# A change to a kernel

A Trainium2 kernel in Tile for eight cores. Each change is traced through the code before it is run; then its result is given, and at the end why.

## The inputs

From the reference program:

~~~python
D_MODEL = 1024
BATCH = 1
SEQ = 1024
DEPTH = 1
N_BRANCH = 3
A_WIDTH = D_MODEL
A_GROUPS = 4
A_CHUNK = 128
B_HEADS = 8
B_HEAD_DIM = 64
B_WIDTH = B_HEADS * B_HEAD_DIM
Q_BLOCK = 128
C_HEADS = 8
C_HEAD_DIM = 64
C_WIDTH = C_HEADS * C_HEAD_DIM
C_DECAY_LORA = 64
C_AAA_LORA = 64
C_MV_LORA = 32
C_GATE_LORA = 128
C_GN_EPS = 64e-5
D_FF = ((8 * D_MODEL // 3 + 255) // 256) * 256
A_COLS = 2 * A_WIDTH
B_COLS = 3 * B_WIDTH + B_HEADS
C_COLS = 3 * C_WIDTH + C_DECAY_LORA + C_AAA_LORA + C_GATE_LORA
G_COLS = N_BRANCH * D_MODEL
IN_COLS = A_COLS + B_COLS + C_COLS + G_COLS
IN_SPLITS = (A_COLS, A_COLS + B_COLS, A_COLS + B_COLS + C_COLS)
B_SPLITS = (B_WIDTH, 2 * B_WIDTH, 3 * B_WIDTH)
C_SPLITS = (C_WIDTH, 2 * C_WIDTH, 3 * C_WIDTH, 3 * C_WIDTH + C_DECAY_LORA,
            3 * C_WIDTH + C_DECAY_LORA + C_AAA_LORA)
NORM_EPS = 1e-6
LN_EPS = 1e-5
kernel_name = 'hybrid_gated_gmlp_fox_rwkv7'
_first_inputs = setup_float32
_narrow_inputs = setup_float32
~~~

The reference program's inputs, by name, type and shape, before any split over the cores:

~~~text
x: bfloat16 [1, 1024, 1024]
norm_mix: bfloat16 [1, 1024]
w_in: bfloat16 [1, 1024, 8456]
gate_bias: bfloat16 [1, 3, 1024]
a_ln_g: bfloat16 [1, 1024]
a_ln_b: bfloat16 [1, 1024]
a_w_s: bfloat16 [1, 4, 128, 128]
a_b_s: bfloat16 [1, 4, 128]
b_f_bias: bfloat16 [1, 8]
c_mu: bfloat16 [1, 1792]
c_w0: bfloat16 [1, 512]
c_w_up: bfloat16 [1, 64, 512]
c_a0: bfloat16 [1, 512]
c_a_up: bfloat16 [1, 64, 512]
c_g_up: bfloat16 [1, 128, 512]
c_k_k: bfloat16 [1, 512]
c_k_a: bfloat16 [1, 512]
c_r_k: bfloat16 [1, 8, 64]
c_lnx_g: bfloat16 [1, 512]
c_lnx_b: bfloat16 [1, 512]
c_v0: bfloat16 [0, 512]
c_v_down: bfloat16 [0, 512, 32]
c_v_up: bfloat16 [0, 32, 512]
p_a: bfloat16 [1, 1024, 1024]
p_b: bfloat16 [1, 512, 1024]
p_c: bfloat16 [1, 512, 1024]
w_out: bfloat16 [1, 1024, 1024]
norm_ffn: bfloat16 [1, 1024]
w_gate_up: bfloat16 [1, 1024, 5632]
w_down: bfloat16 [1, 2816, 1024]
norm_final: bfloat16 [1024]
~~~

## The kernel

This version passes the check below. Parts that the changes do not touch are left out, as marked.

~~~python
import contextlib
import numpy as np
import ml_dtypes
import concourse.bass as bass
from concourse import mybir
BF = mybir.dt.bfloat16
F32 = mybir.dt.float32
AF = mybir.ActivationFunctionType
ALU = mybir.AluOpType
AX = ("core_a", "core_b", "hbm")
GRP = [list(range(8))]
B0, C0, G0 = 2048, 3592, 5384
# ... lines 13 to 45 left out
    return np.concatenate(arrs, axis=1).astype(ml_dtypes.bfloat16), off
def kernel(tc, ins, outs):
    nc = tc.nc
    V, S, G, T, DQ = nc.vector, nc.scalar, nc.gpsimd, nc.tensor, nc.sync
# ... lines 50 to 52 left out
    SYNC = mybir.DependencyInfo(mybir.DependencyClass.Sync, mybir.DependencyReason.DATA)
    def act(out, in_, f, **kw):
        return S.activation(out, in_, f, **kw)
    def after(a, b):
        tc.add_manual_dep(a.ins, b.ins.name, NOSYNC, reason="table order")
    with contextlib.ExitStack() as es:
# ... lines 59 to 62 left out
        p1 = s1.enter_context(tc.sbuf_pool(name="p1", bufs=1))
        s0 = es.enter_context(contextlib.ExitStack())
        p0 = s0.enter_context(tc.sbuf_pool(name="p0", bufs=1, side="right"))
        pid = DQ.partition_id()
        def bank(dt=F32, tag="cr"):
            return ps.tile([128, 512 if dt == F32 else 1024], dt, tag=tag, name=tag, bufs={"cr": 3, "sb": 2, "fl": 1, "nt": 2}[tag])
        def fbank(dt=F32):
            return bank(dt, "fl")
        def nbank(dt=F32):
            return bank(dt, "nt")
        C = cp.tile([128, tab.shape[1]], BF, name="ctab_s")
        def cst(k):
            o, n = off[k]
            return C[:, o:o + n]
# ... lines 77 to 79 left out
        rx_u = cp.tile([128, 8, 128], BF, name="rx_u")
        rx_v = cp.tile([128, 8, 128], BF, name="rx_v")
        rx_g = cp.tile([128, 8, 384], BF, name="rx_g")
        rx_yb = cp.tile([128, 8, 64], BF, name="rx_yb")
        rx_yc = cp.tile([64, 8, 128], BF, name="rx_yc")
        asT = cp.tile([128, 512], BF, name="asT")
        vec = cp.tile([128, 40], F32, name="vec")
        vom = cp.tile([128, 40], F32, name="vom")
        vhf = cp.tile([128, 40], F32, name="vhf")
        sc = cp.tile([128, 8], F32, name="sc")
        up = cp.tile([128, 8, 128], BF, name="up")
        vp = cp.tile([128, 8, 128], BF, name="vp")
        gp = cp.tile([128, 8, 384], BF, name="gp", tag="gp")
        payb = cp.tile([128, 8, 64], BF, name="payb")
        payc = cp.tile([64, 1024], BF, name="payc")
        xT = p0.tile([128, 8, 1024], BF, name="xT")
        Wlo = p0.tile([128, 8, 256], BF, name="Wlo")
        WF = p0.tile([128, 8, 1], BF, name="WF")
        W5 = p0.tile([128, 8, 320], BF, name="W5")
        WU = p0.tile([128, 8, 704], BF, name="WU")
        wup = p1.tile([128, 64], BF, name="wup")
        gupw = p1.tile([128, 64], BF, name="gupw")
        stg = p1.tile([40, 128], BF, name="stg")
        fbt = p1.tile([1, 1], BF, name="fbt")
        bsr = p1.tile([1, 512], BF, name="bsr")
        win = ins["w_in"][0].rearrange("(k p) n -> p k n", p=128)
        x = ins["x"][0]
        DQ.dma_start(out=C[:, 0:128], in_=tabd[:, 0:128])
        stga = p1.tile([10, 128], BF, name="stga")
        DQ.dma_start(out=stga[0:8, :], in_=ins["norm_mix"][0].rearrange("(k p) -> k p", p=128))
        DQ.dma_start(out=stga[8:10, :], in_=ins["c_mu"][0, 1536:1792].rearrange("(k p) -> k p", p=128))
        xtags = ["ar", "bmat", "kmat", "R1", "WZ"]
        xin = []
        for i in range(8):
            xin.append(p1.tile([128, 1024], BF, tag=xtags[i % 5], name="xin"))
        for i in range(4):
            DQ.dma_start(out=xin[i][:], in_=x[i * 128:(i + 1) * 128, :])
        DQ.dma_start(out=xo[:], in_=x[bass.ds(pid * 128, 128), :])
        for i in range(4, 8):
            xl = DQ.dma_start(out=xin[i][:], in_=x[i * 128:(i + 1) * 128, :])
        after(DQ.dma_start(out=Wlo[:], in_=win[:, :, C0 + 1536:C0 + 1792]), xl)
        for j, o in enumerate((C0 + 512, C0, C0 + 1024, B0, B0 + 512)):
            DQ.dma_start(out=W5[:, :, j * 64:(j + 1) * 64], in_=win[:, :, bass.ds(pid * 64 + o, 64)])
            if j == 1:
                cmu3 = ins["c_mu"][0, 0:1536].rearrange("(r j) -> r j", r=3)[:, bass.ds(pid * 64, 64)]
                DQ.dma_start(out=stg[7:10, :].rearrange("o (a j) -> o a j", a=2), in_=cmu3[:, None, :].to_broadcast([3, 2, 64]))
                DQ.dma_start(out=stg[10:13, :], in_=ins["gate_bias"][0].rearrange("b (k p) -> (b k) p", p=128)[bass.ds(pid * 3, 3), :])
                DQ.dma_start(out=WF[:], in_=win[:, :, bass.ds(pid + (B0 + 1536), 1)])
                DQ.dma_start(out=wup[0:64, :], in_=ins["c_w_up"][0])
                DQ.dma_start(out=wup[64:128, :], in_=ins["c_a_up"][0])
        DQ.dma_start(out=C[:, 128:], in_=tabd[:, 128:])
# ... lines 131 to 139 stand in the diff
        V.memset(sc[:, 2:3], 0.5 * float(np.log(65536.0)))
        V.memset(sc[:, 3:4], -0.5)
        V.memset(sc[:, 4:5], 1.0)
        eps6, epsg, kkb, mhalf, one1 = (sc[:, i:i + 1] for i in range(5))
        def rpow(dst, src, eps):
            G.tensor_scalar(out=dst, in0=src, scalar1=eps, scalar2=None, op0=ALU.add)
            G.tensor_tensor(out=dst, in0=dst, in1=mhalf, op=ALU.pow)
        for j, k in enumerate(("c_k_k", "c_w0", "c_a0", "c_k_a", "c_lnx_g", "c_lnx_b")):
            G.dma_start(out=stg[j:1 + j, :].rearrange("o (a j) -> o a j", a=2), in_=ins[k][0:1, None, :].to_broadcast([1, 2, 64]))
        G.dma_start(out=stg[6:7, :].rearrange("o (a j) -> o a j", a=2), in_=ins["c_r_k"][0][0:1, None, :].to_broadcast([1, 2, 64]))
        G.dma_start(out=stg[13:21, :], in_=ins["norm_ffn"][0].rearrange("(k p) -> k p", p=128))
        G.dma_start(out=fbt[:], in_=ins["b_f_bias"][0:1, :])
        G.dma_start(out=bsr[:], in_=ins["a_b_s"][0].rearrange("g t -> (g t)")[None, :])
        gm = cp.tile([128, 8], F32, name="gm")
        vn_ = ["kk", "w0", "a0", "ka", "lxg", "lxb", "rk", "mur", "muk", "muv"]
        ix = {n: 10 + i for i, n in enumerate(vn_)}
        def vc(n, t=vec):
            return t[:, ix[n]:ix[n] + 1]
        gffn = vec[:, 23:31]
        def sl(h):
            return slice(64 * h, 64 * h + 64)
        def cs(g):
            return slice(64 * g, 64 * g + 64)
        def v3(t, b=64):
            return t[:].rearrange("p (a b) -> p a b", b=b)
# ... lines 165 to 176 left out
            j = p1.tile([128, 1024], BF, tag="prT", name="sqa", bufs=2)
            act(j[:], xs[i][:], AF.Square, accum_out=ssx[:, i:i + 1])
        def sq_v(i):
            j = p1.tile([128, 1024], BF, tag="pr", name="sqv", bufs=2)
# ... lines 181 to 184 left out
        def scale(i, e=None):
# ... lines 186 to 194 left out
        def evac(h, k, e):
            src = pts[h][k // 2][:, (k % 2) * 512:(k % 2) * 512 + 512]
            dst = xT[:, k, h * 512:h * 512 + 512]
# ... lines 198 to 201 left out
        def hs_mm(j):
            p = bank()
            for k in range(8):
                for h in range(2):
                    T.matmul(p[sl(h), :], W5[:, k, j * 64:(j + 1) * 64], xT[:, k, h * 512:h * 512 + 512], start=(k == 0), stop=(k == 7))
            return p
        def hs_a(t, p, mu):
            act(t[:], p[:], AF.Copy, scale=vc(mu, vom))
        def hs_v(t, p, mu):
            V.scalar_tensor_tensor(out=t[:, 1:512], in0=p[:, 0:511], scalar=vc(mu), in1=t[:, 1:512], op0=ALU.mult, op1=ALU.add)
            V.scalar_tensor_tensor(out=t[64:128, 0:1], in0=p[0:64, 511:512], scalar=vc(mu)[0:64, :], in1=t[64:128, 0:1], op0=ALU.mult, op1=ALU.add)
        kT, rT, vT = t1("kT"), t1("rT"), t1("vT")
        kks, kkr, kkT = t1("kks"), t1("kkr"), t1("kkT")
        kn8 = p1.tile([128, 8], F32, name="kn8")
        rn8 = p1.tile([128, 8], BF, name="rn8")
# ... lines 217 to 220 left out
        fn = p1.tile([128, 8], F32, name="fn")
        fw = p1.tile([128, 40], F32, name="fw")
        fx = p1.tile([128, 8], F32, name="fx")
# ... lines 224 to 226 left out
        lop = p1.tile([128, 2, 129], BF, name="lop")
        lall = p1.tile([128, 8, 258], BF, name="lall", tag="lall")
        qa = p1.tile([128, 1024], BF, name="qa")
        ka = p1.tile([128, 1024], BF, name="ka")
        la4 = lall[:].rearrange("p r (a b) -> p r a b", a=2)
        l1, l2 = la4[:, :, 0, 0:128], la4[:, :, 1, 0:128]
        G.memset(qa[64:67, :], 1.0)
        mupf = p1.tile([128, 256], F32, name="mupf")
# ... lines 235 to 242 left out
        bulk = []
        def ld_bulk(out, in_):
            d = DQ.dma_start(out=out, in_=in_)
            prev = bulk[0] if len(bulk) < 4 else bulk[-3]
            tc.add_manual_dep(d.ins, prev.ins.name, SYNC, reason="few loads in flight")
            bulk.append(d)
        def a2a(dst, src):
            with tc.collective(replica_groups=GRP, shared_outs=[dst], sems=1) as cc:
                (recv,) = cc.sems
                cc.remote_dma_broadcast_einops(dst, src, remote_sem=recv, rearrange="R p S f -> S p R f")
                cc.wait_inc(recv, 16, acquire=[dst])
        def m4(n):
            return cst(n)[:, None, :].to_broadcast([128, 4, 128])
        def mh(n):
            return cst(n)[:, None, :].to_broadcast([128, 4, 64])
        def cA(s):
            return slice(256 * s, 256 * s + 256)
        def gA(s):
            return slice(4 * s, 4 * s + 4)
        ET = mybir.EngineType
        wgu = ins["w_gate_up"][0].rearrange("(k p) n -> p k n", p=128)
        gus = []
        def load_gu(j, pool, tag):
            t = pool.tile([128, 8, 2, 512], BF, name="gu", tag=tag)
            w = 512 if j < 5 else 256
            for s_ in range(2):
                for k in range(0, 8, 4):
# ... lines 270 to 275 stand in the diff
        for i in range(6):
            T.matmul(pwm[:], wm[:, 0:128], wm[:], start=True, stop=True)
        pva = bank(BF)
        T.transpose(pva[:, 0:10], stga[:, :], idt[0:10, 0:10])
        for i in range(8):
            T.matmul(pwm[:], wm[:, 0:128], wm[:], start=True, stop=True)
        V.tensor_copy(vec[:, 0:10], pva[:, 0:10])
        V.tensor_scalar(out=vom[:, 8:10], in0=vec[:, 8:10], scalar1=-1.0, scalar2=1.0, op0=ALU.mult, op1=ALU.add)
        V.tensor_scalar(out=gm[:], in0=vec[:, 0:8], scalar1=32.0, scalar2=None, op0=ALU.mult)
# ... lines 285 to 288 left out
        scale(0)
        scale(1)
# ... lines 291 to 307 left out
        scale(4)
        scale(5)
        scale(6)
        pt = bank(BF, "sb")
        for k in range(8):
            T.transpose(pt[:, k * 128:(k + 1) * 128], xh[4][:, k * 128:(k + 1) * 128], idt)
        sq_a(8)
        trans(5, 1, 0)
        trans(6, 1, 1)
# ... lines 317 to 323 stand in the diff
        scale(7)
        scale(8)
        pl_ = bank(F32, "sb")
        for i in range(2):
            for k in range(8):
                T.matmul(pl_[:, i * 128:(i + 1) * 128], Wlo[:, k, i * 128:(i + 1) * 128], xoT[:, k, :], start=(k == 0), stop=(k == 7))
        trans(7, 1, 2)
        trans(8, 1, 3)
# ... lines 332 to 523 stand in the diff
        for t_, n_, o_, m_ in ((pa_w, "p_a", 0, 8), (pbc_w, "p_b", 0, 4), (pbc_w, "p_c", 4, 4), (wo_w, "w_out", 0, 8)):
            for k in range(0, m_, 2):
                ld_bulk(t_[:, o_ + k:o_ + k + 2, :], ins[n_][0].rearrange("(k p) n -> p k n", p=128)[:, k:k + 2, :])
        lng = cp.tile([128, 1024], BF, name="lng")
        lnb = cp.tile([128, 1024], BF, name="lnb")
        nfin = cp.tile([128, 1024], BF, name="nfin")
        ld_bulk(lng[:], ins["a_ln_g"][0:1, :].to_broadcast([128, 1024]))
        ld_bulk(lnb[:], ins["a_ln_b"][0:1, :].to_broadcast([128, 1024]))
        ld_bulk(nfin[:], ins["norm_final"][None, :].to_broadcast([128, 1024]))
        l1v = lall[:].rearrange("p (h s q) c -> p h s q c", h=2, s=2)[:, :, :, :, 0:128]
        pa_, pw = fbank(), bank(F32, "sb")
        for h in range(2):
            T.matmul(pa_[sl(h), :], wup[64:128, :], l1[64:128, 4 * h:4 * h + 4, :], start=True, stop=True)
        for s in range(2):
# ... lines 538 to 562 stand in the diff
            for h in range(2):
                T.matmul(pk[sl(h), c * 128:(c + 1) * 128], rn8[:, 2 * c + h:2 * c + h + 1].to_broadcast([128, 64]), idt, start=True, stop=True)
        pv_ = hs_mm(2)
        for s in range(2):
            V.tensor_tensor(out=kkT[:, cA(s)], in0=kkr[:, cA(s)], in1=pk[:, cA(s)], op=ALU.mult)
# ... lines 568 to 575 stand in the diff
        def chunkmm(lt, dst, mask, s):
            p = bank()
            for g in range(4):
                for h in range(2):
                    T.matmul(p[sl(h), g * 128:(g + 1) * 128], lt[sl(h), cs(s * 4 + g)], ar[sl(h), s * 4 + g, :], start=True, stop=True)
            V.tensor_tensor(out=dst[:, gA(s), :], in0=v3(p, 128), in1=m4(mask), op=ALU.mult)
        TT = p1.tile([128, 8, 64], BF, tag="TT", name="TT", bufs=2)
        Tm = p1.tile([128, 8, 64], BF, tag="Tm", name="Tm", bufs=2)
        for s in range(2):
            p = bank()
            for g in range(4):
                for h in range(2):
                    T.matmul(p[sl(h), cs(g)], ar[sl(h), s * 4 + g, 0:64], bT[sl(h), cs(s * 4 + g)], start=True, stop=True)
            chunkmm(bT, bmat, "mbcn", s)
            V.tensor_tensor(out=Tm[:, gA(s)], in0=v3(p)[:, 0:4], in1=mh("ml1"), op=ALU.mult)
            V.tensor_tensor(out=Tm[:, gA(s)], in0=Tm[:, gA(s)], in1=mh("identh"), op=ALU.add)
            V.tensor_tensor(out=TT[:, gA(s)], in0=bmat[:, gA(s), 0:64], in1=mh("mt0"), op=ALU.mult)
            V.tensor_tensor(out=TT[:, gA(s)], in0=TT[:, gA(s)], in1=mh("identh"), op=ALU.add)
            G.tensor_tensor(out=BL[0][:, gA(s)], in0=bmat[:, gA(s), 0:64], in1=mh("mt1"), op=ALU.mult)
            fill(0.5)
        for l in range(2, 6):
            G.tensor_tensor(out=BL[l - 1][:], in0=bmat[:, :, 0:64], in1=cst("mt%d" % l)[:, None, :].to_broadcast([128, 8, 64]), op=ALU.mult)
        box = []
        def rside():
            V.tensor_tensor(out=kaT[:], in0=kp[:], in1=e2[:], op=ALU.mult)
            hs_v(vT, pv_, "muv")
            for s_ in (1,):
                for (src, dst, sc_) in ((lambda h, g: ar[sl(h), g, 0:64], R1[:, :, 0:64], 1.0), (lambda h, g: bT[sl(h), cs(g)], nat["b"][:], -0.5)):
                    p = bank(BF, "sb")
                    for h, g in HG:
                        T.transpose(p[sl(h), cs(g)], src(h, g), idt[sl(h), sl(h)])
                    yield 0.27
                    act(dst, p[:, 0:512].rearrange("p (a b) -> p a b", b=64), AF.Copy, scale=sc_)
            vcT = t1("vcT", tag="vcT")
            pvc = bank(F32, "sb")
            T.matmul(pvc[:], cst("cen"), vT[:], start=True, stop=True)
            yield 0.27
            act(vcT[:], pvc[:], AF.Copy)
            for s in range(2):
                p = bank(F32, "sb")
                for g in range(4):
                    for h in range(2):
                        T.matmul(p[sl(h), g * 128:(g + 1) * 128], kaT[sl(h), cs(s * 4 + g)], ar[sl(h), s * 4 + g, :], start=True, stop=True)
                yield 0.3
                V.tensor_tensor(out=kmat[:, gA(s), :], in0=v3(p, 128), in1=m4("mbc"), op=ALU.mult)
            for (src, dst) in ((vcT, nat["v"]), (kaT, nat["k"])):
                p = bank(BF, "sb")
                for h, g in HG:
                    T.transpose(p[sl(h), cs(g)], src[sl(h), cs(g)], idt[sl(h), sl(h)])
                yield 0.27
                act(dst[:], p[:, 0:512].rearrange("p (a b) -> p a b", b=64), AF.Copy)
            p = bank(F32, "sb")
            for h, g in HG:
# ... lines 629 to 634 stand in the diff
            pb_ = bank(F32, "sb")
            T.matmul(pb_[:], cst("bones"), rkk[:], start=True, stop=True)
            yield 0.27
            V.tensor_scalar(out=l2, in0=l2, scalar1=0.5, scalar2=0.5, op0=ALU.mult, op1=ALU.add)
            V.tensor_tensor(out=bon[:], in0=pb_[:], in1=vT[:], op=ALU.mult)
            pg = bank(F32, "sb")
            for h in range(2):
                T.matmul(pg[sl(h), :], gupw[:], l2[:, 4 * h:4 * h + 4, :], start=True, stop=True)
            yield 0.27
            gT = t1("gT", tag="e2")
            box.append(gT)
            act(gT[:], pg[:], AF.Copy)
            V.scalar_tensor_tensor(out=bon[:], in0=bon[:], scalar=vc("lxb"), in1=gT[:], op0=ALU.add, op1=ALU.mult)
# ... lines 648 to 654 stand in the diff
                for h in range(2):
                    gg = q * 4 + g
                    T.matmul(dst[sl(h), cs(g)], lf[sl(h), gg, :], rf[sl(h), gg, :], start=first, stop=first or g == 3)
        def evq(q, dst, src):
            if q == 0:
                V.tensor_copy(dst, src)
            else:
                act(dst, src, AF.Copy)
        def pq4(p):
            return p[:, 0:256].rearrange("p (a b) -> p a b", b=64)
        for l in range(5):
            X = p1.tile([128, 8, 64], BF, tag="X", name="X", bufs=2)
            TTn = p1.tile([128, 8, 64], BF, tag="TT", name="TT", bufs=2)
            Tn = p1.tile([128, 8, 64], BF, tag="Tm", name="Tm", bufs=2) if l < 4 else None
            for q in range(2):
                pX = bank()
                for h in range(2):
# ... lines 672 to 678 stand in the diff
                    half_mm(pM, TT, X, q, True)
                    evq(q, Tn[:, gA(q), :], pq4(pM))
            for q in range(2):
# ... lines 682 to 691 stand in the diff
            for g in range(4):
                for h in range(2):
                    T.matmul(p[sl(h), g * 128:(g + 1) * 128], TT[sl(h), gg * 4 + g, :], R1[sl(h), gg * 4 + g, :], start=True, stop=True)
            evq(gg, WZ[:, gg * 4:gg * 4 + 4, :], v3(p, 128))
        fill(0.6)
        MT = p1.tile([128, 8, 64], BF, name="MT", tag="ath")
        QT = p1.tile([128, 8, 64], BF, name="QT", tag="kkT")
        Nx = p1.tile([128, 8, 128], F32, name="Nx", tag="lall")
        St = p1.tile([128, 8, 128], BF, name="St", tag="F1")
        Se = p1.tile([128, 64], BF, name="Se")
        G.memset(Nx[:, :, 64:128], 0.0)
        pM, pN, pQ = bank(), bank(), bank()
        for h in range(2):
            T.matmul(pM[sl(h), :], idt[sl(h), sl(h)], idh[sl(h), None, :].to_broadcast([64, 8, 64]), start=True, stop=False)
        for h, g in HG:
            T.matmul(pM[sl(h), cs(g)], WZ[sl(h), g, 0:64], nat["b"][sl(h), g, :], start=False, stop=(g == 7))
# ... lines 708 to 712 left out
        V.tensor_tensor(out=Nx[:, :, 0:64], in0=v3(pN), in1=eL[:, :, None].to_broadcast([128, 8, 64]), op=ALU.mult)
# ... lines 714 to 720 left out
        py, pz = bank(), bank(F32, "sb")
        for g in range(8):
            p = bank()
            for h in range(2):
                if g < 7 or h == 0:
                    T.matmul(p[sl(h), 0:128], MT[sl(h), g, :], St[sl(h), g, :], start=True, stop=True)
            if g < 7:
                V.scalar_tensor_tensor(out=St[:, g + 1, :], in0=p[:, 0:128], scalar=eL[:, g:g + 1], in1=Nx[:, g, :], op0=ALU.mult, op1=ALU.add)
            else:
                V.scalar_tensor_tensor(out=Se[64:128, :], in0=p[0:64, 0:64], scalar=eL[0:64, g:g + 1], in1=Nx[0:64, g, 0:64], op0=ALU.mult, op1=ALU.add)
            if g == 0:
                for i, (h, g_) in enumerate(HG):
                    T.matmul(py[sl(h), cs(g_)], nat["v"][sl(h), g_, :], kmat[sl(h), g_, 64:128], start=(i < 2), stop=False)
            elif g == 1:
                for i, (h, g_) in enumerate(HG):
                    T.matmul(py[sl(h), cs(g_)], WZ[sl(h), g_, 64:128], bmat[sl(h), g_, 64:128], start=False, stop=False)
# ... lines 737 to 747 stand in the diff
        pvv = bank()
        T.matmul(pvv[:], cst("bones"), ysq[:], start=True, stop=True)
        yr = t1("yr", dt=F32, tag="F2")
        yd = t1("yd", tag="kf")
        act(yr[:], pvv[:], AF.Ln, scale=1.0 / 64, bias=epsg)
        act(yr[:], yr[:], AF.Exp, scale=-0.5)
        V.tensor_tensor(out=yd[:], in0=py[:], in1=gT[:], op=ALU.mult)
        fill(2.0)
        V.tensor_tensor(out=yd[:], in0=yd[:], in1=yr[:], op=ALU.mult)
        for h in range(2):
            V.tensor_tensor(out=payc[:, h * 512:h * 512 + 512], in0=yd[sl(h), :], in1=bon[sl(h), :], op=ALU.add)
        a2a(rx_yc[:], payc[:].rearrange("p (s f) -> p s f", f=128))
        drain(nst)
        drain(ast)
        gup = gup[0]
        V.tensor_tensor(out=v3(asT, 128), in0=v3(asT, 128), in1=m4("mup"), op=ALU.mult)
# ... lines 764 to 771 left out
        V.tensor_scalar(out=vn[:], in0=rv, scalar1=mv[:, 0:1], scalar2=mv[:, 3:4], op0=ALU.subtract, op1=ALU.mult)
        V.tensor_tensor(out=vn[:], in0=vn[:], in1=lng[:], op=ALU.mult)
        V.tensor_tensor(out=vn[:], in0=vn[:], in1=lnb[:], op=ALU.add)
# ... lines 775 to 815 left out
        p2 = es.enter_context(tc.sbuf_pool(name="p2", bufs=1, reuse_waits="tile"))
# ... lines 817 to 845 left out
        V.tensor_scalar(out=h2[:], in0=x1[:], scalar1=r2, scalar2=None, op0=ALU.mult)
# ... lines 847 to 858 left out
        for j in range(6):
            nb = 4 if j < 5 else 2
# ... lines 861 to 880 left out
        V.scalar_tensor_tensor(out=ob[:], in0=x1[:], scalar=r3, in1=nfin[:], op0=ALU.mult, op1=ALU.mult)
        every = pl.tile([128, 8, 1024], BF, name="every", tag="wa")
        with tc.collective(replica_groups=GRP, shared_outs=[every[:]], sems=1) as cc:
            (recv,) = cc.sems
            cc.remote_dma_broadcast_einops(every[:], ob[:], remote_sem=recv, repeat="R p f -> S p R f")
            cc.wait_inc(recv, 16, acquire=[every[:]])
        DQ.dma_start(out=outs[0][0].rearrange("(r p) f -> p r f", p=128), in_=every[:])
~~~

## The check

Each version is built for the chip and then run in the instruction-level simulator with its race detector on. The run must end, and the outputs must be finite and agree with the reference within bounds. A version can fail by a data race, a semaphore race, a deadlock, NaN or inf, wrong values, a read of memory that it has not written, or a refusal by the build. The simulator fills memory that was never written with NaN and refuses most reads of bytes that still belong to an earlier tile. Tile gives a tile its slot at its first write; tiles of one tag take their slots in the order in which the code first writes them, while other ready work may be reordered; a deadlock over slots is found when the kernel is built.

## Change 1, to the kernel above

~~~diff
--- before.py
+++ after.py
@@ -131,9 +131,6 @@
         DQ.dma_start(out=gupw[:], in_=ins["c_g_up"][0])
         DQ.dma_start(out=WU[:, :, 512:640], in_=win[:, :, bass.ds(pid * 128 + 1024, 128)])
         DQ.dma_start(out=WU[:, :, 640:704], in_=win[:, :, bass.ds(pid * 64 + (B0 + 1024), 64)])
-        DQ.dma_start(out=WU[:, :, 0:128], in_=win[:, :, bass.ds(pid * 128, 128)])
-        DQ.dma_start(out=WU[:, :, 128:512], in_=win[:, :, bass.ds(pid * 384 + G0, 384)])
-        DQ.dma_start_transpose(out=asT[:, None, :], in_=ins["a_w_s"][0].rearrange("g t s -> (g t) s"))
         idt = cst("ident")
         V.memset(sc[:, 0:1], 1024e-6)
         V.memset(sc[:, 1:2], 64e-5)
@@ -270,6 +267,190 @@
                     ld_bulk(t[:, k:k + 4, s_, 0:w], wgu[:, k:k + 4, 2816 * s_ + j * 512:2816 * s_ + j * 512 + w])
             gus.append(t)
         es.enter_context(tc.manual_schedule(engines={ET.PE, ET.Activation, ET.DVE, ET.Pool}))
+        side, main = [], []
+        turn = [0]
+        def fill(us):
+            while us > 0 and (side or main):
+                turn[0] ^= 1
+                q = side if side and (turn[0] or not main) else main
+                try:
+                    us -= next(q[0])
+                except StopIteration:
+                    q.pop(0)
+        def drain(g):
+            while g in side or g in main:
+                q = side if g in side else main
+                if q is main and side:
+                    fill(0.01)
+                    continue
+                try:
+                    next(q[0])
+                except StopIteration:
+                    q.pop(0)
+        def natural():
+            todo = []
+            acc = [0.0]
+            def tick(c):
+                acc[0] += c
+                if acc[0] > 0.35:
+                    acc[0] = 0.0
+                    if todo:
+                        todo.pop(0)[1]()
+                return c
+            def flush(j):
+                while todo and todo[0][0] <= j:
+                    todo.pop(0)[1]()
+            def gelu(j, dst, p, n):
+                sqt = p1.tile([128, 4, 128], BF, name="gsq", bufs=2)
+                tht = p1.tile([128, 4, 128], BF, name="gth", bufs=2)
+                sq, th = sqt[:, 0:n, :], tht[:, 0:n, :]
+                todo.append((j, lambda: act(sq, p, AF.Square, scale=0.044715 ** 0.5)))
+                todo.append((j, lambda: V.scalar_tensor_tensor(out=sq, in0=sq, scalar=1.0, in1=p, op0=ALU.add, op1=ALU.mult)))
+                todo.append((j, lambda: act(th, sq, AF.Tanh, scale=(2.0 / np.pi) ** 0.5)))
+                todo.append((j, lambda: V.scalar_tensor_tensor(out=dst, in0=th, scalar=1.0, in1=p, op0=ALU.add, op1=ALU.mult)))
+            j = 0
+            for h in range(2):
+                hs = slice(h * 512, h * 512 + 512)
+                p = nbank()
+                for k in range(8):
+                    T.matmul(p[:], W5[:, k, 192:320], xT[:, k, hs], start=(k == 0), stop=(k == 7))
+                    yield tick(0.264)
+                def ev(p=p, hs=hs):
+                    act(qa[0:64, hs], p[0:64, :], AF.Copy, scale=0.125)
+                    act(ka[0:64, hs], p[64:128, :], AF.Copy)
+                todo.append((j, ev))
+                j += 1
+            vnat = p1.tile([128, 8, 64], BF, name="vnat", tag="vnat")
+            box2.append(vnat)
+            for q in range(4):
+                flush(j - 2)
+                p = nbank()
+                pq = p[:, 0:384].rearrange("p (a b) -> p a b", b=192)
+                for i in range(2):
+                    t = q * 2 + i
+                    for k in range(8):
+                        T.matmul(pq[:, i, :], xT[:, k, t * 128:(t + 1) * 128], WU[:, k, 512:704], start=(k == 0), stop=(k == 7))
+                        yield tick(0.1)
+                todo.append((j, lambda q=q, pq=pq: act(vnat[:, q * 2:q * 2 + 2, :], pq[:, :, 128:192], AF.Copy)))
+                gelu(j, vp[:, 2 * q:2 * q + 2, :], pq[:, :, 0:128], 2)
+                if q == 3:
+                    todo.append((j, lambda: a2a(rx_v[:], vp[:])))
+                j += 1
+            for b in range(4):
+                for h in range(2):
+                    hs = slice(h * 512, h * 512 + 512)
+                    flush(j - 2)
+                    p = nbank()
+                    for k in range(8):
+                        T.matmul(p[:], WU[:, k, b * 128:(b + 1) * 128], xT[:, k, hs], start=(k == 0), stop=(k == 7))
+                        yield tick(0.264)
+                    if b == 0:
+                        gelu(j, up[:, 4 * h:4 * h + 4, :], v3(p, 128), 4)
+                        if h == 1:
+                            todo.append((j, lambda: a2a(rx_u[:], up[:])))
+                    else:
+                        todo.append((j, lambda b=b, h=h, p=p: act(gp[:, 4 * h:4 * h + 4, (b - 1) * 128:b * 128], v3(p, 128), AF.Tanh, scale=0.5, bias=vhf[:, 19 + b:20 + b])))
+                        if b == 3 and h == 1:
+                            todo.append((j, lambda: a2a(rx_g[:], gp[:])))
+                    j += 1
+            flush(j)
+            pf = nbank()
+            for t in range(8):
+                for k in range(8):
+                    T.matmul(pf[:, t:t + 1], xT[:, k, t * 128:(t + 1) * 128], WF[:, k, :], start=(k == 0), stop=False)
+                T.matmul(pf[:, t:t + 1], cst("ones")[0:1, :], fbt[:], start=False, stop=True)
+                yield 0.25
+            V.tensor_copy(fn[:], pf[:, 0:8])
+            s0.close()
+            gup.append(es.enter_context(tc.sbuf_pool(name="gup", bufs=2, side="right", reuse_waits="tile")))
+            load_gu(0, gup[0], "gu")
+            load_gu(1, gup[0], "gu")
+        gup, box2 = [], []
+        def attention():
+            S.preload_act_table_set("natural_log_exp_and_others")
+            act(fw[:, 0:8], fn[:], AF.Abs)
+            act(fw[:, 0:8], fw[:, 0:8], AF.Exp, scale=-1.0)
+            act(fw[:, 0:8], fw[:, 0:8], AF.Ln, bias=one1)
+            act(mupf[:, 0:128], cst("mup"), AF.Copy)
+            yield 0.3
+            V.scalar_tensor_tensor(out=fw[:, 8:16], in0=fn[:], scalar=0.0, in1=fw[:, 0:8], op0=ALU.min, op1=ALU.subtract)
+            V.tensor_tensor_scan(fx[:, 1:8], one1.to_broadcast([128, 7]), fw[:, 8:15], 0.0, op0=ALU.mult, op1=ALU.add)
+            pc_ = fbank()
+            T.matmul(pc_[:, 0:8], mupf[:, 0:128], fw[:, 8:16], start=True, stop=False)
+            T.matmul(pc_[:, 0:8], mupf[:, 128:256], fx[:], start=False, stop=True)
+            yield 0.3
+            c3n = p1.tile([128, 8, 4], BF, name="c3n")
+            V.tensor_scalar(out=fw[:, 16:24], in0=pc_[:, 0:8], scalar1=-1.0, scalar2=None, op0=ALU.mult)
+            for i in range(3):
+                V.tensor_copy(c3n[:, :, i], fw[:, 16:24])
+                if i < 2:
+                    V.tensor_tensor(out=fw[:, 16:24], in0=fw[:, 16:24], in1=c3n[:, :, i], op=ALU.subtract)
+            yield 0.5
+            for h in range(2):
+                p = nbank()
+                for i in range(4):
+                    T.matmul(p[64:67, i * 128:(i + 1) * 128], c3n[:, 4 * h + i, 0:3], idt, start=True, stop=True)
+                yield 0.3
+                act(ka[64:67, h * 512:h * 512 + 512], p[64:67, :], AF.Copy)
+            sts, prs, pbs = {}, {}, {}
+            vnat = box2[0]
+            for i in range(9):
+                nk = (i + 1) * 128
+                nb = (nk + 511) // 512
+                if i < 8:
+                    st = p1.tile([128, 8], F32, name="st", bufs=4)
+                    sts[i] = st
+                    pbk = []
+                    for b in range(nb):
+                        w = min(512, nk - b * 512)
+                        p = bank(F32, "sb" if i % 2 else "nt")
+                        lastb = b == nb - 1
+                        T.matmul(p[:, 0:w], qa[0:67, i * 128:(i + 1) * 128], ka[0:67, b * 512:b * 512 + w], start=True, stop=not lastb)
+                        if lastb:
+                            T.matmul(p[:, w - 128:w], idt, cst("mneg"), start=False, stop=True)
+                        pbk.append((p, w))
+                        yield 0.264
+                    pbs[i] = pbk
+                if i > 0:
+                    j = i - 1
+                    ptp = fbank(BF)
+                    prj = prs.pop(j)
+                    for b in range(j + 1):
+                        T.transpose(ptp[:, b * 128:(b + 1) * 128], prj[:, b * 128:(b + 1) * 128], idt)
+                        if b % 4 == 3:
+                            yield 0.264
+                if i < 8:
+                    for b in range(nb):
+                        p, w = pbk[b]
+                        V.tensor_reduce(out=st[:, b:b + 1], in_=p[:, 0:w], axis=mybir.AxisListType.X, op=ALU.max, negate=True)
+                    if nb == 2:
+                        V.tensor_tensor(out=st[:, 0:1], in0=st[:, 0:1], in1=st[:, 1:2], op=ALU.min)
+                if i > 0:
+                    prT = p1.tile([128, 1024], BF, name="prT", bufs=2)
+                    if j % 2:
+                        act(prT[:, 0:(j + 1) * 128], ptp[:, 0:(j + 1) * 128], AF.Copy)
+                    else:
+                        V.tensor_copy(prT[:, 0:(j + 1) * 128], ptp[:, 0:(j + 1) * 128])
+                yield 0.3
+                if i < 8:
+                    pr = p1.tile([128, 1024], BF, name="pr", bufs=2)
+                    prs[i] = pr
+                    for b in range(nb):
+                        p, w = pbk[b]
+                        act(pr[:, b * 512:b * 512 + w], p[:, 0:w], AF.Exp, bias=st[:, 0:1], accum_out=st[:, 3 + b:4 + b])
+                if i > 0:
+                    po = pbs.pop(j)[0][0]
+                    for b in range(j + 1):
+                        T.matmul(po[:, 0:64], prT[:, b * 128:(b + 1) * 128], vnat[:, b, :], start=(b == 0), stop=(b == j))
+                    sj = sts.pop(j)
+                    if j >= 4:
+                        V.tensor_tensor(out=sj[:, 3:4], in0=sj[:, 3:4], in1=sj[:, 4:5], op=ALU.add)
+                    V.reciprocal(sj[:, 5:6], sj[:, 3:4])
+                    yield 0.3
+                    act(payb[:, j, :], po[:, 0:64], AF.Copy, scale=sj[:, 5:6])
+            a2a(rx_yb[:], payb[:])
+        nst, ast = natural(), attention()
+        main += [nst, ast]
         S.preload_act_table_set("natural_log_exp_and_others")
         V.memset(fx[:, 0:1], 0.0)
         pwm = fbank()
@@ -317,7 +498,6 @@
         for k in (2, 3):
             evac(0, k, "v")
         rstd(7, 9)
-        S.preload_act_table_set("exp_and_others")
         for k in range(4, 8):
             evac(0, k, "a")
         V.tensor_tensor(out=xoT[:], in0=pt[:].rearrange("p (a b) -> p a b", b=128), in1=gm[:, :, None].to_broadcast([128, 8, 128]), op=ALU.mult)
@@ -332,192 +512,42 @@
         for i in range(2):
             mu, om = vec[:, 8 + i:9 + i], vom[:, 8 + i:9 + i]
             pi = pl_[:, i * 128:(i + 1) * 128]
-            act(lop[:, i, 0:128], pi, AF.Copy, scale=om)
-            act(lop[:, i, 128:129], pi[:, 127:128], AF.Copy, scale=mu)
+            V.tensor_scalar(out=lop[:, i, 0:128], in0=pi, scalar1=om, scalar2=None, op0=ALU.mult)
+            V.tensor_scalar(out=lop[:, i, 128:129], in0=pi[:, 127:128], scalar1=mu, scalar2=None, op0=ALU.mult)
             V.scalar_tensor_tensor(out=lop[:, i, 1:128], in0=pi[:, 0:127], scalar=mu, in1=lop[:, i, 1:128], op0=ALU.mult, op1=ALU.add)
         with tc.collective(replica_groups=GRP, shared_outs=[lall[:]], sems=1) as cc:
             (recv,) = cc.sems
             cc.remote_dma_broadcast_einops(lall[:], lop[:].rearrange("p a b -> p (a b)"), remote_sem=recv, repeat="R p f -> S p R f")
             cc.wait_inc(recv, 16, acquire=[lall[:]])
-        pf = nbank()
-        def fmm(t):
-            for k in range(8):
-                T.matmul(pf[:, t:t + 1], xT[:, k, t * 128:(t + 1) * 128], WF[:, k, :], start=(k == 0), stop=False)
-            T.matmul(pf[:, t:t + 1], cst("ones")[0:1, :], fbt[:], start=False, stop=True)
         pv = bank(BF, "sb")
         T.transpose(pv[:, 0:21], stg[0:21, :], idt[0:21, 0:21])
-        for t in range(4):
-            fmm(t)
+        fill(2.1)
         for k in range(8):
             evac(1, k, "a" if k % 2 else "v")
+        S.preload_act_table_set("exp_and_others")
         V.tensor_copy(vec[:, 10:31], pv[:, 0:21])
         V.tensor_scalar(out=vom[:, 10:31], in0=vec[:, 10:31], scalar1=-1.0, scalar2=1.0, op0=ALU.mult, op1=ALU.add)
         V.tensor_scalar(out=vhf[:, 10:31], in0=vec[:, 10:31], scalar1=0.5, scalar2=None, op0=ALU.mult)
         V.tensor_scalar(out=kfb[:], in0=vc("ka", vhf), scalar1=-1.0, scalar2=1.0, op0=ALU.mult, op1=ALU.add)
-        for t in range(4, 8):
-            fmm(t)
-        V.tensor_copy(fn[:], pf[:, 0:8])
-        streams = []
-        def fill(us):
-            while us > 0 and streams:
-                try:
-                    us -= next(streams[0])
-                except StopIteration:
-                    streams.pop(0)
-        def drain(g):
-            while g in streams:
-                fill(0.01)
-        def gelu2(dst, p, n):
-            sqt = p1.tile([128, 4, 128], BF, name="gsq", bufs=2)
-            sq = sqt[:, 0:n, :]
-            act(sq, p, AF.Square, scale=0.044715 ** 0.5)
-            V.scalar_tensor_tensor(out=sq, in0=sq, scalar=1.0, in1=p, op0=ALU.add, op1=ALU.mult)
-            tht = p1.tile([128, 4, 128], BF, name="gth", bufs=2)
-            th = tht[:, 0:n, :]
-            act(th, sq, AF.Tanh, scale=(2.0 / np.pi) ** 0.5)
-            V.scalar_tensor_tensor(out=dst, in0=th, scalar=1.0, in1=p, op0=ALU.add, op1=ALU.mult)
-        def natural():
-            pend = []
-            def step(e):
-                if pend:
-                    pend.pop()()
-                pend.append(e)
-            for h in range(2):
-                hs = slice(h * 512, h * 512 + 512)
-                p = nbank()
-                for k in range(8):
-                    T.matmul(p[:], W5[:, k, 192:320], xT[:, k, hs], start=(k == 0), stop=(k == 7))
-                    yield 0.264
-                def ev(p=p, hs=hs):
-                    act(qa[0:64, hs], p[0:64, :], AF.Copy, scale=0.125)
-                    act(ka[0:64, hs], p[64:128, :], AF.Copy)
-                step(ev)
-            vnat = p1.tile([128, 8, 64], BF, name="vnat", tag="vnat")
-            box2.append(vnat)
-            for q in range(4):
-                p = nbank()
-                pq = p[:, 0:384].rearrange("p (a b) -> p a b", b=192)
-                for i in range(2):
-                    t = q * 2 + i
-                    for k in range(8):
-                        T.matmul(pq[:, i, :], xT[:, k, t * 128:(t + 1) * 128], WU[:, k, 512:704], start=(k == 0), stop=(k == 7))
-                        yield 0.1
-                def ev(q=q, pq=pq):
-                    gelu2(vp[:, 2 * q:2 * q + 2, :], pq[:, :, 0:128], 2)
-                    act(vnat[:, q * 2:q * 2 + 2, :], pq[:, :, 128:192], AF.Copy)
-                    if q == 3:
-                        a2a(rx_v[:], vp[:])
-                step(ev)
-            for b in range(4):
-                for h in range(2):
-                    hs = slice(h * 512, h * 512 + 512)
-                    p = nbank()
-                    for k in range(8):
-                        T.matmul(p[:], WU[:, k, b * 128:(b + 1) * 128], xT[:, k, hs], start=(k == 0), stop=(k == 7))
-                        yield 0.264
-                    def ev(b=b, h=h, p=p):
-                        if b == 0:
-                            gelu2(up[:, 4 * h:4 * h + 4, :], v3(p, 128), 4)
-                            if h == 1:
-                                a2a(rx_u[:], up[:])
-                        else:
-                            act(gp[:, 4 * h:4 * h + 4, (b - 1) * 128:b * 128], v3(p, 128), AF.Tanh, scale=0.5, bias=vhf[:, 19 + b:20 + b])
-                            if b == 3 and h == 1:
-                                a2a(rx_g[:], gp[:])
-                    step(ev)
-            step(None)
-            s0.close()
-            gup.append(es.enter_context(tc.sbuf_pool(name="gup", bufs=2, side="right", reuse_waits="tile")))
-            load_gu(0, gup[0], "gu")
-            load_gu(1, gup[0], "gu")
-        gup, box2 = [], []
-        def attention():
-            S.preload_act_table_set("natural_log_exp_and_others")
-            act(fw[:, 0:8], fn[:], AF.Abs)
-            act(fw[:, 0:8], fw[:, 0:8], AF.Exp, scale=-1.0)
-            act(fw[:, 0:8], fw[:, 0:8], AF.Ln, bias=one1)
-            V.scalar_tensor_tensor(out=fw[:, 8:16], in0=fn[:], scalar=0.0, in1=fw[:, 0:8], op0=ALU.min, op1=ALU.subtract)
-            V.tensor_tensor_scan(fx[:, 1:8], one1.to_broadcast([128, 7]), fw[:, 8:15], 0.0, op0=ALU.mult, op1=ALU.add)
-            act(mupf[:, 0:128], cst("mup"), AF.Copy)
-            pc_ = fbank()
-            T.matmul(pc_[:, 0:8], mupf[:, 0:128], fw[:, 8:16], start=True, stop=False)
-            T.matmul(pc_[:, 0:8], mupf[:, 128:256], fx[:], start=False, stop=True)
-            yield 0.1
-            c3n = p1.tile([128, 8, 4], BF, name="c3n")
-            V.tensor_scalar(out=fw[:, 16:24], in0=pc_[:, 0:8], scalar1=-1.0, scalar2=None, op0=ALU.mult)
-            for i in range(3):
-                V.tensor_copy(c3n[:, :, i], fw[:, 16:24])
-                if i < 2:
-                    V.tensor_tensor(out=fw[:, 16:24], in0=fw[:, 16:24], in1=c3n[:, :, i], op=ALU.subtract)
-            yield 0.3
-            for h in range(2):
-                p = nbank()
-                for i in range(4):
-                    T.matmul(p[64:67, i * 128:(i + 1) * 128], c3n[:, 4 * h + i, 0:3], idt, start=True, stop=True)
-                yield 0.3
-                act(ka[64:67, h * 512:h * 512 + 512], p[64:67, :], AF.Copy)
-            sts, prs, prTs = {}, {}, {}
-            vnat = box2[0]
-            def scores(i):
-                nk = (i + 1) * 128
-                nb = (nk + 511) // 512
-                st = p1.tile([128, 8], F32, name="st", bufs=4)
-                sts[i] = st
-                pbk = []
-                for b in range(nb):
-                    w = min(512, nk - b * 512)
-                    p = bank(F32, "sb")
-                    lastb = b == nb - 1
-                    T.matmul(p[:, 0:w], qa[0:67, i * 128:(i + 1) * 128], ka[0:67, b * 512:b * 512 + w], start=True, stop=not lastb)
-                    if lastb:
-                        T.matmul(p[:, w - 128:w], idt, cst("mneg"), start=False, stop=True)
-                    pbk.append((p, w))
-                yield 0.264 * nb
-                for b in range(nb):
-                    p, w = pbk[b]
-                    V.tensor_reduce(out=st[:, b:b + 1], in_=p[:, 0:w], axis=mybir.AxisListType.X, op=ALU.max, negate=True)
-                if nb == 2:
-                    V.tensor_tensor(out=st[:, 0:1], in0=st[:, 0:1], in1=st[:, 1:2], op=ALU.min)
-                pr = p1.tile([128, 1024], BF, name="pr", bufs=2)
-                prs[i] = pr
-                for b in range(nb):
-                    p, w = pbk[b]
-                    act(pr[:, b * 512:b * 512 + w], p[:, 0:w], AF.Exp, bias=st[:, 0:1], accum_out=st[:, 3 + b:4 + b])
-                if nb == 2:
-                    V.tensor_tensor(out=st[:, 3:4], in0=st[:, 3:4], in1=st[:, 4:5], op=ALU.add)
-                V.reciprocal(st[:, 5:6], st[:, 3:4])
-            def probs(i):
-                nk = (i + 1) * 128
-                ptp = fbank(BF)
-                pr = prs.pop(i)
-                for b in range(i + 1):
-                    T.transpose(ptp[:, b * 128:(b + 1) * 128], pr[:, b * 128:(b + 1) * 128], idt)
-                    yield 0.066
-                prT = p1.tile([128, 1024], BF, name="prT", bufs=2)
-                prTs[i] = prT
-                V.tensor_copy(prT[:, 0:nk], ptp[:, 0:nk])
-            def outp(i):
-                po = nbank()
-                prT = prTs.pop(i)
-                for b in range(i + 1):
-                    T.matmul(po[:, 0:64], prT[:, b * 128:(b + 1) * 128], vnat[:, b, :], start=(b == 0), stop=(b == i))
-                    yield 0.033
-                act(payb[:, i, :], po[:, 0:64], AF.Copy, scale=sts.pop(i)[:, 5:6])
-            for i in range(10):
-                if i < 8:
-                    yield from scores(i)
-                if 0 <= i - 1 < 8:
-                    yield from probs(i - 1)
-                if i >= 2:
-                    yield from outp(i - 2)
-            a2a(rx_yb[:], payb[:])
-        nst = natural()
-        ast = attention()
-        streams += [nst, ast]
         pk_ = hs_mm(0)
         hs_a(kT, pk_, "muk")
-        fill(1.0)
+        hs_v(kT, pk_, "muk")
+        pr_ = hs_mm(1)
+        hs_a(rT, pr_, "mur")
+        V.tensor_scalar(out=kkr[:], in0=kT[:], scalar1=vc("kk"), scalar2=None, op0=ALU.mult)
+        V.tensor_tensor(out=kks[:], in0=kkr[:], in1=kkr[:], op=ALU.mult)
+        pkt, pk = bank(F32, "sb"), bank()
+        for c in range(4):
+            T.matmul(pkt[:, 2 * c:2 * c + 2], kks[:, c * 128:(c + 1) * 128], cst("bones")[:, 0::64], start=True, stop=True)
+        V.tensor_scalar(out=kn8[:], in0=pkt[:, 0:8], scalar1=1e-24, scalar2=None, op0=ALU.max)
+        hs_v(rT, pr_, "mur")
+        for s in range(2):
+            G.tensor_tensor(out=rn8[:, 4 * s:4 * s + 4], in0=kn8[:, 4 * s:4 * s + 4], in1=mhalf.to_broadcast([128, 4]), op=ALU.pow)
         bulk.append(V.tensor_tensor(out=la4[:, 1:8, :, 0], in0=la4[:, 1:8, :, 0], in1=la4[:, 0:7, :, 128], op=ALU.add))
+        ld_bulk(WU[:, :, 0:128], win[:, :, bass.ds(pid * 128, 128)])
+        ld_bulk(WU[:, :, 128:512], win[:, :, bass.ds(pid * 384 + G0, 384)])
+        tr_ = DQ.dma_start_transpose(out=asT[:, None, :], in_=ins["a_w_s"][0].rearrange("g t s -> (g t) s"))
+        tc.add_manual_dep(tr_.ins, bulk[0].ins.name, SYNC, reason="few loads in flight")
         pa_w = pl.tile([128, 8, 1024], BF, name="pa_w", tag="wa")
         pbc_w = pl.tile([128, 8, 1024], BF, name="pbc_w", tag="wbc")
         wo_w = pl.tile([128, 8, 1024], BF, name="wo_w", tag="wo")
@@ -538,25 +568,15 @@
             act(l1v[0:64, :, s], l1v[0:64, :, s], AF.Tanh)
             for h in range(2):
                 T.matmul(pw[sl(h), cA(s)], wup[0:64, :], l1v[0:64, h, s], start=True, stop=True)
-        hs_v(kT, pk_, "muk")
-        V.tensor_scalar(out=kkr[:], in0=kT[:], scalar1=vc("kk"), scalar2=None, op0=ALU.mult)
-        V.tensor_tensor(out=kks[:], in0=kkr[:], in1=kkr[:], op=ALU.mult)
         for s in range(2):
             act(ld[:, cA(s)], pw[:, cA(s)], AF.Tanh, scale=0.5, bias=vc("w0", vhf))
         act(ath[:], pa_[:], AF.Tanh, scale=0.5, bias=vc("a0", vhf))
-        pkt, pk = bank(F32, "sb"), bank()
-        for c in range(4):
-            T.matmul(pkt[:, 2 * c:2 * c + 2], kks[:, c * 128:(c + 1) * 128], cst("bones")[:, 0::64], start=True, stop=True)
-        V.tensor_scalar(out=kn8[:], in0=pkt[:, 0:8], scalar1=1e-24, scalar2=None, op0=ALU.max)
-        G.tensor_tensor(out=rn8[:], in0=kn8[:], in1=mhalf.to_broadcast([128, 8]), op=ALU.pow)
-        pr_ = hs_mm(1)
         act(kf[:], ath[:], AF.Identity, scale=vc("ka", vhf), bias=kfb[:])
         for s in range(2):
             V.tensor_scalar(out=ld[:, cA(s)], in0=ld[:, cA(s)], scalar1=-0.5 * EM05, scalar2=-0.5 * EM05, op0=ALU.mult, op1=ALU.add)
             V.tensor_tensor_scan(cc_[:, cA(s)], smask[:, cA(s)], ld[:, cA(s)], 0.0, op0=ALU.mult, op1=ALU.add)
             act(e2[:, cA(s)], cc_[:, cA(s)], AF.Exp, scale=-1.0)
             act(e3[:, gA(s), 1:65], v3(cc_)[:, gA(s)], AF.Exp)
-        hs_a(rT, pr_, "mur")
         act(eL[:], v3(cc_)[:, :, 63], AF.Exp)
         G.tensor_tensor(out=kp[:], in0=kT[:], in1=kf[:], op=ALU.mult)
         for c in range(4):
@@ -568,8 +588,6 @@
             V.scalar_tensor_tensor(out=bpos[:, cA(s)], in0=ath[:, cA(s)], scalar=1.0, in1=kkT[:, cA(s)], op0=ALU.add, op1=ALU.mult)
             V.tensor_tensor(out=bT[:, cA(s)], in0=bpos[:, cA(s)], in1=e2[:, cA(s)], op=ALU.mult)
             V.tensor_tensor(out=ar[:, gA(s), 0:64], in0=v3(kkT)[:, gA(s)], in1=e3[:, gA(s), 0:64], op=ALU.mult)
-            if s == 0:
-                hs_v(rT, pr_, "mur")
             V.tensor_tensor(out=ar[:, gA(s), 64:128], in0=v3(rT)[:, gA(s)], in1=e3[:, gA(s), 1:65], op=ALU.mult)
         hs_a(vT, pv_, "muv")
         fill(2.0)
@@ -629,6 +647,7 @@
                 T.matmul(p[sl(h), cs(g)], kmat[sl(h), g, 0:64], nat["v"][sl(h), g, :], start=True, stop=True)
             yield 0.27
             act(R1[:, :, 64:128], v3(p), AF.Copy)
+        def rside2():
             act(l2, l2, AF.Tanh, scale=0.5)
             rkk = t1("rkk", tag="kks")
             V.scalar_tensor_tensor(out=rkk[:], in0=rT[:], scalar=vc("rk"), in1=kp[:], op0=ALU.mult, op1=ALU.mult)
@@ -648,7 +667,7 @@
             V.tensor_scalar(out=gT[:], in0=gT[:], scalar1=vc("lxg"), scalar2=None, op0=ALU.mult)
         bon = t1("bon", tag="kkr")
         rst = rside()
-        streams.insert(0, rst)
+        side.append(rst)
         idq = idh[:, None, :].to_broadcast([128, 4, 64])
         def half_mm(dst, lf, rf, q, first):
             for g in range(4):
@@ -672,7 +691,7 @@
                     T.matmul(pX[sl(h), 0:256], idt[sl(h), sl(h)], idq[sl(h)], start=True, stop=False)
                 half_mm(pX, BL[l], Tm, q, False)
                 evq(q, X[:, gA(q), :], pq4(pX))
-            fill(0.5)
+            fill(0.8)
             if l < 4:
                 for q in range(2):
                     pM = bank()
@@ -682,10 +701,11 @@
                 pT = bank()
                 half_mm(pT, X, TT, q, True)
                 evq(q, TTn[:, gA(q), :], pq4(pT))
-            fill(0.5)
+            fill(0.8)
             TT, Tm = TTn, Tn
         drain(rst)
-        gT = box[0]
+        rst2 = rside2()
+        side.append(rst2)
         WZ = p1.tile([128, 8, 128], BF, name="WZ", tag="WZ")
         for gg in range(2):
             p = bank()
@@ -737,11 +757,13 @@
             for h in range(2):
                 T.matmul(py[sl(h), cs(g)], St[sl(h), g, 0:64], QT[sl(h), g, :], start=False, stop=(g == 7 and h == 0))
             T.matmul(pz[64:128, cs(g)], St[64:128, g, 64:128], QT[64:128, g, :], start=True, stop=True)
-            fill(0.35)
+            fill(0.5)
         Zt = t1("Zt", tag="vcT")
         act(Zt[64:128, :], pz[64:128, :], AF.Copy)
         T.matmul(py[64:128, :], Se[64:128, :], Zt[64:128, :], start=False, stop=True)
         fill(0.6)
+        drain(rst2)
+        gT = box[0]
         drain(nst)
         ysq = t1("ysq", tag="kks")
         act(ysq[:], py[:], AF.Square)
~~~

### Trace

1. Hunks in order.
 - Setup: three loads go: WU[0:128], WU[128:512], and the transpose into asT.
 - Large insert: `side`/`main` queues, new `fill`/`drain`, `natural` with a `todo` list, `fn` moved into `natural`, `attention` using banks "nt"/"sb"/"fl".
 - Table preload moved; `lop` evacuation moved from ScalarE to VectorE.
 - The early `pf` block goes, `fill(2.1)` comes in; k and r projections move earlier; WU and asT loads return after `bulk[0]`.
 - Removed `hs_v`/`hs_a` calls and norm block (moved up).
 - `rside` split: `def rside2():` takes l2, rkk, pb_, pg, gT, bon.
 - `side.append(rst)`; level fills 0.5 to 0.8; `rst2` appended after `drain(rst)`; main-loop fill 0.5; `drain(rst2)` and `gT = box[0]` later.

2. WU loads. Could `natural` read WU[0:512] before it is written? `fill(2.1)` makes calls of 0.264: seven give 1.848, eight give 2.112, so eight calls, all on `W5[:, k, 192:320]` and xT columns 0:512, which `evac(0, k)` has written. The next fill is `fill(2.0)`, after both `ld_bulk(WU...)`. The b loop comes later still. Closed by that order.

3. `lop`. `V.tensor_scalar(out=lop[:, i, 0:128], in0=pi, scalar1=om, ...)` has one PSUM tensor input, an SBUF output and an fp32 pointer scalar. The Trainium skill's PSUM page allows VectorE one PSUM tensor input. Legal.

4. "nt" banks (2). Unit j allocates after `flush(j - 2)`, so every reader of bank j-2 is already emitted. The first unit is emitted before `evac(1, k)`, as the removed `pf` was; it waits only on evacuations that need earlier transposes. `todo` is first in, first out, so gsq and gth (2 slots each) are also released backwards. `flush(j)` empties the list before `pf`. No cycle here.

5. "cr" and "sb" early. pk_, pr_, pk take three cr slots; pv_ takes pk_'s, last read by `hs_v(kT, pk_, "muk")`, emitted before. pkt is read by the kn8 instruction at once. Closed.

6. Attention. `natural` is main[0], so fn and vnat exist before attention starts. For i=4, two "nt" banks are needed; bank 2's last reader, the payb copy of j=2, is emitted in trip i=3. pz ("sb") is read by Zt before `drain(nst)`. Closed.

7. The split of `rside`. Which tiles live longer now? `l1, l2 = la4[:, :, 0, 0:128], la4[:, :, 1, 0:128]` are views of lall (p1, bufs=1, tag "lall"). `rside2` accesses l2 three times: the ScalarE Tanh in its first call, and in its second call `V.tensor_scalar(out=l2, in0=l2, ...)` and `T.matmul(pg[sl(h), :], gupw[:], l2[:, 4 * h:4 * h + 4, :], ...)`. But `Nx = p1.tile([128, 8, 128], F32, name="Nx", tag="lall")` takes the same single slot, first written by `G.memset(Nx[:, :, 64:128], 0.0)`. Before the change all `l2` accesses were written ahead of this. Now only `fill(0.6)` stands between creating rst2 and Nx. Does it make two side calls? That depends on `turn[0]`.

8. Turn count up to the levels; side is empty, but each pass still toggles.
 - `fill(2.1)`: 8 passes. `fill(2.0)`: 8 passes (h=1). turn 0.
 - `fill(0.5)` in the s loop: yields of 0.1. In doubles 0.5 less five times 0.1 leaves 2.8e-17, above zero, so 6 passes each. After two: 12 of the 64 q yields used, turn 0.

9. Levels, two `fill(0.8)` each. rside yields .27, .27, .27, .3, .3, .27, .27, .27, then ends.
 - l=0 first: side .27, main .1, side .27, main .1, side .27: 5 passes, turn 1, main 14.
 - l=0 second: main .1, side .3, main .1, side .3; the remainder in doubles is 5.6e-17, so main once more: 5 passes, turn 0, main 17, side 5.
 - l=1 first: side, main, side, main, side: 5 passes, turn 1, main 19, all 8 side yields used.
 - l=1 second: main .1; then side ends by StopIteration and is popped (a pass that toggles); then main alone. 0.8 less eight times 0.1 leaves 1.4e-16, so nine main calls in all: 10 passes, turn 1, main 28.
 - l=2, l=3: four fills of 9 passes: main 37, 46, 55, 64; turn 0, 1, 0, 1.
 - l=4: yields are now 0.264. Three leave 0.008, so 4 passes each; turn 1 after both.

10. `drain(rst)` finds rst gone and toggles nothing; the WZ block does not toggle either. Then `fill(0.6)`: turn becomes 0, main .264, left .336; turn 1, side .27, left .066; turn 0, main .264, finished. Only one side call. So rside2 stops at `yield 0.27` after pb_; its second call falls in a later fill, after the Nx memset and, by the printed order, at the earliest in whatever follows it. Lines 708 to 712 and 714 to 720 are left out, but both follow the memset.

11. Consequence. lall's slot is released only when all its accessors are done, the VectorE scaling of l2 and the pg matmul included. The memset of Nx on Pool waits for that release. On VectorE, `V.tensor_tensor(out=Nx[:, :, 0:64], ...)` also needs Nx's slot. Could the l2 scaling overtake it? `tc.manual_schedule(engines={ET.PE, ET.Activation, ET.DVE, ET.Pool})` keeps these four engines in the written order. If the scaling is written after that Nx write, VectorE waits for a slot that its own later instruction frees: a direct cycle. If an omitted fill put it before, it could escape; the first printed fill after Nx is `fill(0.5)` in the g loop, after `V.scalar_tensor_tensor(out=St[:, g + 1, :], ..., in1=Nx[:, g, :], ...)`, which sits on the same blocked VectorE queue.

12. Other sharing in rside2: rkk takes "kks", whose kks readers are emitted long before, and ysq follows `drain(rst2)`; gT takes "e2" after the kaT read; bon takes "kkr" after kkT. pb_ and pg use the sb slot that pz leaves, pb_'s reader being emitted before pg. These close.

13. Weighing. The loads, PSUM rotation and attention close. The slot of tag "lall" does not: Nx is first written while two lall accesses are still to come on in-order engines. The pass counts are deterministic Python, so this does not depend on timing. A slot deadlock is met at build time, ahead of any simulated access. The remaining doubt is the double rounding in the pass counts, since one parity step would make the second side call come early enough, and the left-out lines. The forecast is a deadlock.

Verdict before the run: it deadlocks (chance of passing: 7 in 100).

### Result

The version deadlocked.

~~~text
concourse.bass_interp.DeadlockException: Deadlock detected!
Tile Nx_1239 (needed by I-1297, InstTensorTensor from kernel.py::733) is waiting for a slot of tag 'lall' of pool 'p1' (bufs=1); all of that tag's slots are held by lall_223.
If the tiles on a line above must be live at the same time, raise bufs= for their tag or give some of them another tag.
Core 0, ins I-1298, InstMemset from kernel.py::734 deadlocked waiting for instruction I-1297, InstTensorTensor from kernel.py::733 to start in instruction I-1298
Core 0, ins I-1299, InstTensorCopy from kernel.py::735 deadlocked waiting for instruction I-1298, InstMemset from kernel.py::734 to complete in instruction I-1299
Core 0, ins I-1322, InstMatmult from kernel.py::746 deadlocked waiting for instruction I-1298, InstMemset from kernel.py::734 to complete in instruction I-1322
Core 0, ins I-1323, InstMatmult from kernel.py::746 deadlocked waiting for instruction I-1299, InstTensorCopy from kernel.py::735 to complete in instruction I-1323
Core 0, ins I-1323, InstMatmult from kernel.py::746 deadlocked waiting for instruction I-1298, InstMemset from kernel.py::734 to complete in instruction I-1323
Core 0, ins I-1323, InstMatmult from kernel.py::746 deadlocked waiting for instruction I-1322, InstMatmult from kernel.py::746 to start in instruction I-1323
Core 0, ins I-1324, InstTensorScalarPtr from kernel.py::748 deadlocked waiting for instruction I-1323, InstMatmult from kernel.py::746 to complete in instruction I-1324
Core 0, ins I-1324, InstTensorScalarPtr from kernel.py::748 deadlocked waiting for instruction I-1242, InstMemset from kernel.py::722 to complete in instruction I-1324
Core 0, ins I-1324, InstTensorScalarPtr from kernel.py::748 deadlocked waiting for instruction I-1322, InstMatmult from kernel.py::746 to complete in instruction I-1324
Core 0, ins I-1324, InstTensorScalarPtr from kernel.py::748 deadlocked waitin
~~~

## Trying a fix

Steps 7, 10 and 11 found this. `lall_223` is the holder; `Nx_1239` is wanted by I-1297, the printed `Nx[:, :, 0:64]` multiply at line 733, and by I-1242, the memset at 722. The `rside` split set it off. Both late `l2` accesses must precede `Nx`.

~~~diff
--- before.py
+++ after.py
@@ -652,9 +652,5 @@
             rkk = t1("rkk", tag="kks")
             V.scalar_tensor_tensor(out=rkk[:], in0=rT[:], scalar=vc("rk"), in1=kp[:], op0=ALU.mult, op1=ALU.mult)
-            pb_ = bank(F32, "sb")
-            T.matmul(pb_[:], cst("bones"), rkk[:], start=True, stop=True)
-            yield 0.27
             V.tensor_scalar(out=l2, in0=l2, scalar1=0.5, scalar2=0.5, op0=ALU.mult, op1=ALU.add)
-            V.tensor_tensor(out=bon[:], in0=pb_[:], in1=vT[:], op=ALU.mult)
             pg = bank(F32, "sb")
             for h in range(2):
@@ -664,4 +660,8 @@
             box.append(gT)
             act(gT[:], pg[:], AF.Copy)
+            pb_ = bank(F32, "sb")
+            T.matmul(pb_[:], cst("bones"), rkk[:], start=True, stop=True)
+            yield 0.27
+            V.tensor_tensor(out=bon[:], in0=pb_[:], in1=vT[:], op=ALU.mult)
             V.scalar_tensor_tensor(out=bon[:], in0=bon[:], scalar=vc("lxb"), in1=gT[:], op0=ALU.add, op1=ALU.mult)
             V.tensor_scalar(out=gT[:], in0=gT[:], scalar1=vc("lxg"), scalar2=None, op0=ALU.mult)
~~~

`fill(0.6)` makes at least one side call at either parity, and that call now holds every remaining `l2` access, so `lall` is released before `Nx`. No space is added. `pg` is read before `pb_` is written, so one `sb` bank is held at a time and `pz` keeps the other. The values are unchanged. The risks are left-out lines that use `sb`, and a second fault in the reordered loads or attention that the build deadlock hid. Chance of passing: 77 in 100.

The patched version passed the check.

The pass confirms that the reordered `rside2` frees `lall` in time and that no second fault was hidden; it was not run on a chip. The patch cures the fault by order alone: every `l2` access of `rside2` now stands before its first yield. The `pb_` matmul and the `bon` product each come one side call later. It still relies on `fill(0.6)` resuming `rside2` once before `Nx`. The forecast left open left-out uses of `sb`; the pass settles that.

## Why change 1 failed

The message states that tag 'lall' has one slot and that `lall_223` holds it. A new tile gets the slot only after the last access of the old one. Under `manual_schedule` an access written behind the new tile's first write on the same engine cannot free it. Before the change the three `l2` accesses that `rside2` now makes stood in `rside`, and `drain(rst)` made sure that they were all written ahead of `Nx`.

On a chip. The build stops while the instructions are being ordered, so no program exists and nothing reaches a chip.

The trace in hindsight. The forecast of the change was right, by the true cause. Step 7 found the shared tag; steps 8 to 10 decided it by the count of side calls in `fill(0.6)`, and their passes and residues hold on a recount; step 11 drew the VectorE cycle. These steps rested on left-out lines holding no fill that changes the outcome, and step 13 doubted the rounding; the result settles both for `Nx`. The pass of the patched version bears out steps 2 to 6, which closed the loads, the PSUM rotation and attention, for the check.

To carry over. When part of a generator is deferred past a drain, list every tile it still touches, views included. For each, check whether a new tile of the same tag needs its slot before the deferred accesses to the old tile are certain to have been emitted on the in-order engines.
